# A change to a kernel

A Trainium2 kernel in Tile. Each change is traced through the code before it is run; then its result is given, and at the end why.

## The inputs

From the reference program:

~~~python
D_MODEL = 1024
BATCH = 1
SEQ = 512
DEPTH = 1
N_HEADS = 16
HEAD_DIM = 64
N_KV = 4
HPG = N_HEADS // N_KV
ATTN_DIM = N_HEADS * HEAD_DIM
KV_DIM = N_KV * HEAD_DIM
CMP_BLOCK = 32
CMP_STRIDE = 16
CMP_HIDDEN = 256
SEL_BLOCK = 64
N_SEL = 16
WINDOW = 512
Q_BLOCK = 128
FORCE_BONUS = 1e4
LRU_WIDTH = 1024
LRU_BLOCKS = 16
LRU_BW = LRU_WIDTH // LRU_BLOCKS
CONV_W = 4
LRU_C = 8.0
D_FF = -(-8 * D_MODEL // 768) * 256
IN_DIM = ATTN_DIM + 6 * KV_DIM + 3 * N_HEADS + 2 * LRU_WIDTH + 2 * D_MODEL
EPS = 1e-6
kernel_name = "hybrid_nsa_rglru_gated_block"
~~~

The reference program's inputs, by name, type and shape:

~~~text
x: float32 [1, 512, 1024]
norm1_g: float32 [1, 1024]
w_in: float32 [1, 1024, 6704]
q_norm_g: float32 [1, 64]
k_norm_g: float32 [1, 3, 64]
cmp_pos_k: float32 [1, 32, 64]
cmp_w1_k: float32 [1, 32, 64, 256]
cmp_b1_k: float32 [1, 256]
cmp_w2_k: float32 [1, 256, 64]
cmp_b2_k: float32 [1, 64]
cmp_pos_v: float32 [1, 32, 64]
cmp_w1_v: float32 [1, 32, 64, 256]
cmp_b1_v: float32 [1, 256]
cmp_w2_v: float32 [1, 256, 64]
cmp_b2_v: float32 [1, 64]
conv_w: float32 [1, 4, 1, 1024]
conv_b: float32 [1, 1024]
lru_wa: float32 [1, 16, 64, 64]
lru_ba: float32 [1, 1024]
lru_wi: float32 [1, 16, 64, 64]
lru_bi: float32 [1, 1024]
lru_lambda: float32 [1, 1024]
w_o_attn: float32 [1, 1024, 1024]
w_o_lru: float32 [1, 1024, 1024]
w_out: float32 [1, 1024, 1024]
norm2_g: float32 [1, 1024]
w_gate: float32 [1, 1024, 2816]
w_up: float32 [1, 1024, 2816]
w_down: float32 [1, 2816, 1024]
~~~

## The kernel

This version passes the check below. Parts that the changes do not touch are left out, as marked.

~~~python
import math
from contextlib import ExitStack
import concourse.bass as bass
import concourse.tile as tile
from concourse import mybir
from concourse._compat import with_exitstack
from concourse.masks import make_identity
F32 = mybir.dt.float32
F32R = mybir.dt.float32r
I32 = mybir.dt.int32
AF = mybir.ActivationFunctionType
OP = mybir.AluOpType
# ... lines 13 to 15 left out
P = 128
T = 512
D = 1024
NT = T // P
KT = D // P
NH = 16
NKV = 4
HD = 64
FF = 2816
FT = FF // P
NCMP = 31
# ... lines 27 to 30 left out
C_LRUX = 2608
C_LRUG = 3632
C_MERGE = 4656
V_N1, V_N2, V_CW, V_CB, V_BA, V_BI, V_LAM, V_QG, V_KG, V_PK, V_PV = (
    0, 8, 16, 48, 56, 64, 72, 80, 81, 84, 100)
NVEC = 116
def cm(name, c0):
    return ("cols", name, ((c0, c0 + P),), 0, KT)
def cols(name, ranges, k0, nk):
    return ("cols", name, ranges, k0, nk)
K_COLS = ((1536, 1792), (2048, 2304))
# ... lines 42 to 49 stand in the diff
    L += [("diag", "lru_wa"), ("diag", "lru_wi"), cm("w_in", C_LRUX + P)]
    for c in range(2, 8):
        L += [cm("w_in", C_LRUG + P * c), cm("w_in", C_LRUX + P * c)]
    L += [("w2",)]
    L += [cm("w_in", 1024 + P * c) for c in range(4)]
    for c in range(N_EARLY):
        L += [cm("w_in", C_MERGE + P * c)]
        L += [("w1", "cmp_w1_" + "kv"[j // 4], j % 4) for j in w1_after(c)]
    L += [cols("w_in", K_COLS, 2 * c, 2) for c in range(4)]
    for h in range(2):
        L += [cols("w_in", ((512 * h, 512 * h + 512),), 2 * c, 2) for c in range(4)]
    L += [cols("w_in", V_COLS, 4 * c, 4) for c in range(2)]
    L += [cols("w_in", VG_COLS, 3 * c, min(3, 8 - 3 * c)) for c in range(3)]
    L += [cm("w_in", C_MERGE + P * c) for c in range(N_EARLY, 16)]
    L += [cm("w_o_lru", P * c) for c in range(8)]
    L += [cm("w_o_attn", P * c) for c in range(8)]
    L += [cols("w_out", ((0, D),), k, 1) for k in range(KT)]
# ... lines 67 to 73 stand in the diff
        return key[4] * sum(b - a for a, b in key[2])
    return 256 if key[0] == "w2" else 1024
@with_exitstack
def hybrid_block_kernel(ctx: ExitStack, tc: tile.TileContext, x: bass.AP, wpk: bass.AP,
                        vecs: bass.AP, rows: bass.AP, out: bass.AP):
    nc = tc.nc
    act, dve, pool, pe = nc.scalar, nc.vector, nc.gpsimd, nc.tensor
    ctx.enter_context(tc.manual_schedule())
    def open_pool(**kw):
        es = ExitStack()
        return es.enter_context(tc.tile_pool(reuse_waits="tile", **kw)), es
    def f(ap):
        return ap.bitcast(F32)
    const, _ = open_pool(name="const", bufs=1)
    ctx.enter_context(_)
    dram = ctx.enter_context(tc.tile_pool(name="spill", bufs=1, space=DRAM))
    hpool, _ = open_pool(name="hpool", bufs=16)
    ctx.enter_context(_)
    keys = weight_chunks()
    offs, o = [], 0
    for key in keys:
        offs.append(o)
        o += P * chunk_cols(key)
    class Weights:
# ... lines 98 to 103 stand in the diff
        def load(self, upto):
            while self.loaded <= min(upto, self.last):
                i = self.loaded
                n = chunk_cols(keys[i])
                pool_ = self.raws[i % len(self.raws)]
                raw = pool_.tile([P, 1024], F32, tag="raw", name="raw", bufs=self.raws.count(pool_))
                nc.sync.dma_start(raw[:, :n], bass.AP(tensor=wpk.tensor, offset=wpk.offset + offs[i],
                                                      ap=[[n, P], [1, n]]))
                self.raw[i] = raw[:, :n]
                self.loaded += 1
        def cut_steps(self, upto, on_hi=None, on_lo=None, n_steps=1):
            while self.cut_ <= min(upto, self.stop - 1, self.last):
# ... lines 116 to 122 stand in the diff
                    hi = pool_.tile([P, 1024], F32R, tag="hi", name="whi")[:, :n]
                    lo = pool_.tile([P, 1024], F32R, tag="lo", name="wlo")[:, :n]
                raw = self.raw.pop(i)
                self.parts[i] = (hi, lo)
                self.cut_ += 1
                for c in range(n_steps):
                    sl = slice(c * n // n_steps, (c + 1) * n // n_steps)
                    (on_hi or act.copy)(hi[:, sl], raw[:, sl])
                    yield
                    eng = on_lo or self.los[i % len(self.los)]
                    eng.tensor_tensor(out=lo[:, sl], in0=raw[:, sl], in1=f(hi[:, sl]), op=OP.subtract)
                    yield
        def cut(self, upto, **kw):
            for _ in self.cut_steps(upto, **kw):
                pass
        def get(self, key, k, ahead=1):
            i = self.used
            assert keys[i] == key, (keys[i], key)
            self.used += 1
            self.cut(i + ahead)
            self.load(i + ahead + self.depth)
            hi, lo = self.parts.pop(i)
            return [w.rearrange("p (k c) -> p k c", k=k) for w in (hi, lo)]
    W = Weights()
    def split(hi, lo, src):
        act.copy(hi, src)
        dve.tensor_tensor(out=lo, in0=src, in1=f(hi), op=OP.subtract)
    def split_scaled(hi, lo, src, g):
        act.activation(hi, src, AF.Copy, scale=g)
        dve.scalar_tensor_tensor(lo, src, g, f(hi), op0=OP.mult, op1=OP.subtract)
    def mm3(acc, a, b, start, stop):
        ah, al = a
        bh, bl = b
        pe.matmul(acc, lhsT=ah, rhs=bh, start=start, stop=False)
        pe.matmul(acc, lhsT=ah, rhs=bl, start=False, stop=False)
        pe.matmul(acc, lhsT=al, rhs=bh, start=False, stop=stop)
    def rsqrt_col(y, ss, scale, pool_, v0=None, w0=-0.5 * EPS):
        w = pool_.tile([P, 1], F32, tag="rcw", name="rcw")
        a = pool_.tile([P, 1], F32, tag="rca", name="rca")
        act.activation(a, ss, AF.Sqrt, bias=eps if v0 is None else v0, scale=scale)
# ... lines 163 to 166 left out
    def rsqrt(y, ss, scale, n, pool_):
        v = pool_.tile([P, n], F32, tag="rsv", name="rsv")
        a = pool_.tile([P, n], F32, tag="rsa", name="rsa")
        act.activation(a, ss, AF.Sqrt, bias=eps, scale=scale)
# ... lines 171 to 175 left out
    def square_sum(src, dump, pool_):
        ss = pool_.tile([P, 1], F32, tag="nss", name="nss")
        act.activation(dump, src, AF.Square, accum_out=ss)
        return ss
    ps, ps_es = open_pool(name="ps", bufs=1, space=PSUM)
    PS = {"dense": 4, "s": 2, "t": 2}
    def bank(tag):
        return ps.tile([P, 512], F32, tag=tag, name="ps_" + tag, bufs=PS[tag])
    lru, lru_es = open_pool(name="lru", bufs=1)
    stage2, _ = open_pool(name="stage2", bufs=2, side="right")
    ctx.enter_context(_)
    stage, stage_es = open_pool(name="stage", bufs=3, side="right")
    five = (stage2, stage, stage, stage2, stage)
    W.stage(five, (stage2, stage2, lru), (dve,), 3)
    xa, xa_es = open_pool(name="xa", bufs=2, side="right")
    xs = [xa.tile([P, D], F32, tag="x", name="xt", bufs=4) for _ in range(NT)]
    vec = const.tile([P, NVEC], F32, name="vec")
# ... lines 193 to 197 left out
    nc.sync.dma_start(vec, vecs)
    W.load(0)
    load_x(2)
    W.load(1)
# ... lines 202 to 215 left out
    xn = lru.tile([P, NT, D], F32, tag="m", name="xn")
# ... lines 217 to 220 left out
    def norm1_t(h, k):
        sl = slice(2 * h * P, 2 * h * P + 2 * P)
        pt = bank("t" if k % 2 else "s")[:, :2 * P]
# ... lines 224 to 226 left out
    def mm_cm(acc, w, acts, sl=slice(0, T), between=None):
        wh, wl = w
# ... lines 229 to 234 left out
        acc = bank(tag)
# ... lines 236 to 245 left out
    def lru_consts():
        dve.tensor_scalar(qg, vec[:, V_QG:V_QG + 1], HD ** -0.5, None, op0=OP.mult)
        lam = vec[:, V_LAM:V_LAM + 8]
        e, s, s2, pz = [const.tile([P, 8], F32, name=f"lam{i}") for i in range(4)]
        dve.tensor_scalar(e, lam, -1.0, None, op0=OP.mult)
        dve.tensor_tensor(out=e, in0=e, in1=lam, op=OP.min)
        act.activation(e, e, AF.Sigmoid, bias=tail)
# ... lines 253 to 269 left out
    live = {}
# ... lines 271 to 278 left out
        live[c] = xc
# ... lines 280 to 282 left out
        live[c] = (live[c], xch, xcl)
# ... lines 284 to 288 left out
        live[c] = (xc, pr, pi)
# ... lines 290 to 299 left out
        act.activation(r, pr, AF.Sigmoid, bias=vec[:, V_BA + c:V_BA + c + 1])
        act.activation(t_, r, AF.Tanh, scale=c4[:, c:c + 1])
        act.activation(e1, r, AF.Sigmoid, bias=tail, scale=c8[:, c:c + 1])
        act.activation(i, pi, AF.Sigmoid, bias=vec[:, V_BI + c:V_BI + c + 1])
# ... lines 304 to 314 left out
    def lru_scan(c):
        dve.tensor_tensor(out=tv[:, c, :], in0=tv[:, c, :], in1=mv[:, c, :], op=OP.mult)
        dve.tensor_tensor_scan(mv[:, c, :], av[:, c, :], tv[:, c, :], 0.0, op0=OP.mult, op1=OP.add)
    def lru_outs(*cs):
        outs = []
        for c in cs:
            lr, hi = lt(F32R), lt(F32R)
# ... lines 322 to 324 left out
        for c, lr, hi in outs:
            dve.tensor_tensor(out=lr, in0=f(lr), in1=f(hi), op=OP.subtract)
            for i, m in enumerate((hi, lr)):
                pool.dma_start(lru_d[c, i], f(m))
    lo_half, hi_half = slice(0, 2 * P), slice(2 * P, T)
    acc3 = [bank("dense") for _ in range(3)]
    def step(u, sl, *ks):
        wh, wl = first[u]
        for k in ks:
            mm3(acc3[u][:, sl], (wh[:, k, :], wl[:, k, :]), [m[:, sl] for m in hT[k]], k == 0, k == KT - 1)
    norm1_rows(0)
    norm1_rows(1)
    W.cut(0, on_lo=pool)
    for k in range(KT):
        norm1_t(0, k)
    first = [W.get(cm("w_in", C_LRUG), KT, ahead=0)]
    W.cut(1)
    norm1_rows(2)
    first.append(W.get(cm("w_in", C_LRUX), KT, ahead=0))
    norm1_rows(3)
    W.cut(2)
    W.cut(3, on_lo=pool)
    first.append(W.get(cm("w_in", C_LRUG + P), KT, ahead=0))
# ... lines 348 to 356 left out
    W.cut(4)
# ... lines 358 to 360 left out
    wa = W.get(("diag", "lru_wa"), 8, ahead=0)
    wi = W.get(("diag", "lru_wi"), 8, ahead=1)
    act.copy(gg[:, 0, :], acc3[0])
    lru_conv(0, acc3[1])
    accx = proj_cm(cm("w_in", C_LRUX + P), ahead=1)
    lru_parts(0)
    lru_gates(0)
    for _ in consts:
        pass
    act.copy(gg[:, 1, :], acc3[2])
    for c in range(2, 8):
        accg = proj_cm(cm("w_in", C_LRUG + P * c), ahead=1)
        lru_coeffs(c - 2)
        lru_conv(c - 1, accx)
        accx = proj_cm(cm("w_in", C_LRUX + P * c), ahead=1)
        lru_parts(c - 1)
        if c == 7:
            W.cut(W.used + 1)
        lru_gates(c - 1)
        act.copy(gg[:, c, :], accg)
        if c == 5:
            lru_roots(0, 2)
        elif c == 7:
            lru_roots(4)
        for j in {6: (0, 1), 7: (2, 3)}.get(c, ()):
            lru_scan(j)
        if c == 3:
            pool.iota(dm, pattern=[[-1, 512]], base=384, channel_multiplier=1,
                      allow_small_or_imprecise_dtypes=True)
            pool.iota(cd, pattern=[[P, NT], [-16, 32]], base=-31, channel_multiplier=1,
# ... lines 391 to 396 left out
    xa_es.close()
    bc, bc_es = open_pool(name="bc", bufs=2, side="right")
    bc2, bc2_es = open_pool(name="bc2", bufs=2, side="right")
    kvp = bc2.tile([P, 2, NKV, 256], F32, name="kvp", bufs=1)
    rowt = bc.tile([P, 640], F32, name="rowt", bufs=1)
    nc.sync.dma_start(rowt, rows[:, :640])
    def kv_evac(j, acc, copy):
        for gg2 in range(2):
            for par in range(2):
                o_ = kvp[par * 64:par * 64 + 64, j // 2, 2 * (j % 2) + gg2, :]
                i_ = acc[gg2 * 64:gg2 * 64 + 64, :].rearrange("p (u e) -> p u e", e=2)[:, :, par]
                copy(o_, i_)
    w2 = W.get(("w2",), 4, ahead=2)
    acck = [proj_cm(cm("w_in", 1024), ahead=2)]
# ... lines 411 to 414 left out
    acck.append(proj_cm(cm("w_in", 1024 + P), ahead=2))
    lru_gates(7)
    kv_evac(0, acck[0], act.copy)
    lru_scan(4)
    acck.append(proj_cm(cm("w_in", 1024 + 2 * P), ahead=2))
    kv_evac(1, acck[1], act.copy)
    lru_coeffs(7)
    def merge_gate(c, pool_, acc, **kw):
        mt = pool_.tile([P, T], F32, tag="mt", name="mt", **kw) if pool_ else lt()
        act.activation(mt, acc, AF.Tanh, scale=0.5)
        (nc.sync if pool_ else pool).dma_start(mg_d[c], mt)
# ... lines 426 to 432 stand in the diff
                          in1=pos[:, :, None, None].to_broadcast([P, 8, NKV, NCMP]), op=OP.add)
    def blocks_split(kv, v):
        blk[kv, v] = hi, lo = [bc2.tile([P, 8, P], F32R, tag="blk" + m, name="blk" + m) for m in "hl"]
        split(hi, lo, shifted.rearrange("p j g n -> p j (g n)"))
    def hidden_gelu(kv, hid):
        hx = hxt[:, 256 * kv:256 * kv + 256]
        hu = bc.tile([P, 256], F32, tag="hu", name="hu", bufs=1)
        dve.tensor_tensor(out=hx, in0=hid, in1=rowt[:, 256 * kv:256 * kv + 256], op=OP.add)
        dve.tensor_tensor(out=hu, in0=hx, in1=hx, op=OP.mult)
        dve.tensor_scalar(hu, hu, 0.044715, 1.0, op0=OP.mult, op1=OP.add)
        dve.tensor_tensor(out=hu, in0=hu, in1=hx, op=OP.mult)
# ... lines 444 to 446 left out
    def hidden_t(hx):
        pt = bank("t")[:, :256]
# ... lines 449 to 451 left out
        hl = bc.tile([P, 256], F32R, tag="hl", name="hl", bufs=1)
        split_scaled(hh, hl, pt, 0.5)
        return hh, hl
    def second_layer(kv, hp):
        pc = bank("t")[:, :HD]
        for j in range(2):
            mm3(pc, [m[:, j * P:(j + 1) * P] for m in hp], [m[:, 2 * kv + j, :] for m in w2], j == 0, j == 1)
        kc = bc.tile([P, HD], F32, tag="kc", name="kc")
        dve.tensor_tensor(out=kc, in0=pc, in1=rowt[:, 512 + HD * kv:512 + HD * (kv + 1)], op=OP.add)
# ... lines 461 to 469 left out
    def cmp_keys_t(kc2):
        pt = bank("t")[:, :P]
        pe.transpose(pt, kc2, ident)
        spots = [m[:, 96:].rearrange("p (g n) -> p g n", n=P)[:, :, :32] for m in kpad]
        split_scaled(*spots, pt.rearrange("p (g n) -> p g n", n=32),
                     vec[:, V_KG:V_KG + 1])
    def cmp_values(kc):
        vc = bc.tile([P, P], F32R, tag="vc", name="vc", bufs=1)
        split(vc[:, :HD], vc[:, HD:], kc)
        return vc
    def cmp_values_place(vc):
        for h in range(NH):
# ... lines 482 to 488 stand in the diff
    kv_evac(2, acck[2], act.copy)
    acc = None
    for c in range(N_EARLY):
        prev, acc = acc, proj_cm(cm("w_in", C_MERGE + P * c), ahead=2)
        if c == 5:
            lru_outs(6, 7)
        if c:
            merge_gate(c - 1, None, prev)
        if c == 0:
# ... lines 498 to 505 stand in the diff
            if cc == 0:
                hid[kv] = bank("s")[:, :256]
            for jj in range(4):
                mm3(hid[kv], [m[:, 4 * (n % 2) + jj, :] for m in blk[kv, cc // 2]],
                    [w[:, jj, :] for w in (wh, wl)], cc == 0 and jj == 0, cc == 3 and jj == 3)
        W.cut(W.used + 1)
        W.load(W.used + 4)
        if c == 3:
# ... lines 514 to 528 stand in the diff
            hxs = [hidden_gelu(kv, hid[kv]) for kv in range(2)]
            lru_es.close()
            vpool, v_es = open_pool(name="vpool", bufs=1)
            kpool, k_es = open_pool(name="kpool", bufs=16)
            vst = vpool.tile([P, 2, NT, NKV, P], F32R, name="vst")
            vcx = vpool.tile([P, NH, P], F32R, name="vcx")
            kpad = [vpool.tile([P, 96 + NKV * P], F32R, name=f"kpad{i}") for i in range(2)]
            gates = vpool.tile([P, NT, 48], F32, name="gates")
            gcmp = vpool.tile([P, NT, NH], F32, name="gcmp")
            for m in (vcx, *kpad):
                pool.memset(f(m), 0.0)
    bc2_es.close()
    qpool, q_es = open_pool(name="qpool", bufs=16)
    bt, bt_es = open_pool(name="bt", bufs=2, side="right")
    def tm_keys(ranges, step):
        return [cols("w_in", ranges, k, min(step, KT - k)) for k in range(0, KT, step)]
    def square_rows(src):
        ss = bt.tile([P, NT, 8], F32, tag="hss", name="hss")
        for t in range(NT):
            sq = bc.tile([P, 512], F32, tag="hx", name="sq", bufs=1)
            act.activation(sq, src[:, t, :], AF.Square)
            dve.tensor_reduce(ss[:, t, :], sq.rearrange("p (h d) -> p h d", d=HD), AX.X, OP.add)
        box["ss"] = ss
    def scale_rows(src):
        y = bt.tile([P, NT * 8], F32, tag="hsy", name="hsy")
        rsqrt(y, box["ss"].rearrange("p t h -> p (t h)"), 1.0 / HD, NT * 8, bt)
        for t in range(NT):
            v = src[:, t, :].rearrange("p (h d) -> p h d", d=HD)
            dve.tensor_tensor(out=v, in0=v, in1=y[:, 8 * t:8 * t + 8, None].to_broadcast([P, 8, HD]),
                              op=OP.mult)
    def pair_transpose(src, c):
        pt = bank("t")
        for t in range(NT):
            pe.transpose(pt[:, t * P:(t + 1) * P], src[:, t, c * P:(c + 1) * P], ident)
        return pt
    kst, qst = {}, {}
    def key_stacks(kn, c):
        br, gp2 = divmod(c, 2)
        gain = vec[:, V_KG + 1 + br:V_KG + 2 + br]
        pt = pair_transpose(kn, c)
        rows_ = [(slice(r0, r0 + HD), slice(HD - r0, P - r0)) for r0 in (0, HD)]
        stacks = [[kpool.tile([P, T], F32R, tag="k", name="k" + m) for m in "hl"] for _ in rows_]
        for (_, kl), (_, other) in zip(stacks, rows_):
            pool.memset(f(kl[other]), 0.0)
        for (kh, _), (r, _) in zip(stacks, rows_):
            act.activation(kh[r], pt[r], AF.Copy, scale=gain[r])
        for (kh, kl), (r, _) in zip(stacks, rows_):
            dve.scalar_tensor_tensor(kl[r], pt[r], gain[r], f(kh[r]), op0=OP.mult, op1=OP.subtract)
        for i, ((kh, kl), (r, other)) in enumerate(zip(stacks, rows_)):
            dve.tensor_copy(kh[other], f(kh[r]))
            kst[br, 2 * gp2 + i] = (kh, kl)
    def query_stacks(qn, c, h0):
        pt = pair_transpose(qn, c)
        todo = []
        for p0 in (0, HD):
            h = h0 + 2 * c + p0 // HD
            r0 = HD * (h // 4 % 2)
            src, r, other = slice(p0, p0 + HD), slice(r0, r0 + HD), slice(HD - r0, P - r0)
            q = qst[h] = qpool.tile([P, T], F32R, tag="q", name="q")
            act.activation(q[r], pt[src], AF.Copy, scale=qg[src])
            todo.append((q, src, r, other))
        for q, src, r, other in todo:
            dve.scalar_tensor_tensor(q[other], pt[src], qg[src], f(q[r]), op0=OP.mult, op1=OP.subtract)
    def value_stacks(br, t, acc):
        src = acc[:, :256].rearrange("p (g d) -> p g d", d=HD)
        split(vst[:, br, t, :, :HD], vst[:, br, t, :, HD:], src)
    cycle = ["dense"] * 4 + ["s"] * 2
    n_acc = 0
    def proj_tm(ranges, step, n, between):
        nonlocal n_acc
        accs = []
        for _ in range(NT):
            accs.append(bank(cycle[n_acc % 6])[:, :n])
            n_acc += 1
        k = 0
        for c, key in enumerate(tm_keys(ranges, step)):
            w = W.get(key, key[4], ahead=2)
            for t, acc in enumerate(accs):
                for kk in range(key[4]):
                    mm3(acc, [m[:, t * P:(t + 1) * P] for m in hT[k + kk]], [m[:, kk, :] for m in w],
                        k + kk == 0, k + kk == KT - 1)
# ... lines 610 to 613 left out
    W.stop = keys.index(cm("w_in", C_MERGE + P * N_EARLY))
    kn, qn0 = [bt.tile([P, NT, 512], F32, tag="big", name="kqn") for _ in range(2)]
    box = {}
    def between_k(c):
        if c == 1:
            box["h"] = hidden_t(hxs[0])
        elif c == 2:
            box["k"] = cmp_keys(second_layer(0, box["h"]))
            box["h"] = hidden_t(hxs[1])
        elif c == 3:
            cmp_keys_t(box["k"])
            box["v"] = cmp_values(second_layer(1, box["h"]))
    def between_q(src, stacks):
# ... lines 627 to 636 left out
        for t, acc in enumerate(accs):
# ... lines 638 to 658 left out
    for t, acc in enumerate(accs):
        value_stacks(0, t, acc)
    accs = proj_tm(VG_COLS, 3, 304, between_vg)
    for t, acc in enumerate(accs):
# ... lines 663 to 673 left out
    at, at_es = open_pool(name="attn", bufs=2, side="right")
# ... lines 675 to 678 left out
    aT, pcx, bias, accs, probs, stat, pvs, pts = {}, {}, {}, {}, {}, {}, {}, {}
    cstate = {}
    def head_bias(h):
        bias[h] = at.tile([P, 512], F32, tag="bias", name="bias")
        pool.tensor_scalar(bias[h], dm, -slopes[h], 1.0, op0=OP.mult, op1=OP.mult)
    def cmp_scores(g):
        acc = bank("s")
# ... lines 686 to 691 left out
        acc = cstate[g]
# ... lines 693 to 697 left out
        pt = bank("t")
# ... lines 699 to 702 left out
        pt = cstate[g].rearrange("p (t i n) -> p t i n", i=4, n=32)
# ... lines 704 to 717 left out
        sc, _ = cstate[g]
# ... lines 719 to 733 left out
        sc, _ = cstate.pop(g)
        pt = bank("t")
# ... lines 736 to 740 left out
        pt = cstate[g]
# ... lines 742 to 745 left out
        pt, pch = cstate.pop(g)
# ... lines 747 to 753 left out
        acc = accs[h, br, t] = bank("s")[:, :n]
        lq = qst[h][:, t * P:(t + 1) * P]
        pe.matmul(acc, lhsT=lq, rhs=kh[:, :n], start=True, stop=False)
        pe.matmul(acc, lhsT=lq, rhs=kl[:, :n], start=False, stop=True)
# ... lines 758 to 765 left out
        act.activation(p, p, AF.Exp, bias=stat[h][:, 0, br, t:t + 1], scale=-1.0,
                       accum_out=stat[h][:, 1, br, t:t + 1])
# ... lines 768 to 776 left out
    def probs_t(h, gi):
        pt = bank("t")
        o_ = 0
# ... lines 780 to 789 left out
        pt, ph = pts[h, gi]
# ... lines 791 to 798 left out
    def values(h, gi):
        ph, pl = pts.pop((h, gi))
        o_ = 0
# ... lines 802 to 833 left out
    def lru_load(k):
        pool_, tag = (kpool, "k") if k < 3 else (hpool, "h")
        parts = [pool_.tile([P, T], F32R, tag=tag, name="l" + m) for m in "hl"]
# ... lines 837 to 842 left out
        acc = bank("dense")
# ... lines 844 to 850 left out
        for _ in box["cuts"]:
            pass
        return acc
    def filler():
        for c in range(N_EARLY, 16):
# ... lines 856 to 859 left out
            later.append(lambda c=c, acc=acc: merge_gate(c, at, acc, bufs=1))
        for c in range(8):
# ... lines 862 to 867 left out
            pool_, tag = (hpool, "h") if c < 6 else (kpool, "k")
            u = pool_.tile([P, T], F32, tag=tag, name="u")
            later.append(lambda u=u, m=box["m"], acc=acc: dve.scalar_tensor_tensor(u, m, 1.0, acc, op0=OP.add, op1=OP.mult))
            ml.append(u)
# ... lines 872 to 888 left out
    order = [(h, br, t) for h in range(NH) for br in range(2) for t in range(NT)]
# ... lines 890 to 895 left out
    scores(*order[0])
    lag = None
    pend = []
    for n in range(8 * NH + 9):
        H, j = divmod(n, 8)
        h = H - 1
        if n + 1 < len(order):
            scores(*order[n + 1])
        if H < NH:
            row_max(*order[n])
        if j in (0, 4) and 4 <= n <= 8 * NH:
            normalize((n - 4) // 8, 1 - j // 4)
        if lag is not None:
# ... lines 909 to 912 left out
        new = T_AT.get(j) if 0 <= h < NH else None
        if new is not None:
# ... lines 915 to 919 left out
        if H < NH:
            exponent(*order[n])
            if j == 3 and H + 1 < NH:
                head_bias(H + 1)
        if new is not None:
# ... lines 925 to 930 left out
        if new is not None:
            pend.append((n + (3 if new == 0 else 2), h, new))
        while pend and pend[0][0] <= n:
            _, h_, g_ = pend.pop(0)
# ... lines 935 to 939 left out
    for _ in fill:
# ... lines 941 to 943 left out
    for c in range(8):
        mt = gate_tile(c, tag="lr")
        acc = proj_cm(cm("w_o_attn", P * c), [aT[k] for k in range(8)], tag="s", ahead=1)
        dve.scalar_tensor_tensor(mt, mt, 1.0, acc, op0=OP.add, op1=OP.mult)
        dve.tensor_tensor(out=mt, in0=mt, in1=ml[c], op=OP.add)
        hi = hpool.tile([P, T], F32R, tag="h", name="mh")
        lo = hpool.tile([P, T], F32R, tag="h", name="ml")
        split_scaled(hi, lo, mt, 0.5)
        mT.append((hi, lo))
    at_es.close()
    q_es.close()
    k_es.close()
    v_es.close()
# ... lines 957 to 964 stand in the diff
    ctx.enter_context(_)
    h2p, h2_es = open_pool(name="h2p", bufs=1)
    sp, sp_es = open_pool(name="sums", bufs=2)
    ps, _ = open_pool(name="ps_ffn", bufs=8, space=PSUM)
    ctx.enter_context(_)
    PS.clear()
    PS.update(b=8)
    ring = (stage2, stage3, stage3, stage2, stage3)
    first_key = keys.index(cm("w_gate", 0))
    W.stage(ring, (stage2, stage2), (dve,))
    W.last = first_key - 1
    x2_d = dram.tile([NT, P, D], F32, name="x2_d")
    def half(name="t"):
        return fp.tile([P, 512], F32, tag="t", name=name)
    halves = (slice(0, 512), slice(512, D))
    gain2 = [half("gain2") for _ in halves]
    for sl, g in zip(halves, gain2):
        nc.sync.dma_start(g, rows[:, 640 + sl.start:640 + sl.stop])
    x2, xn2, sums, acc = {}, {}, {}, {}
    def x2_load(t):
        x2[t] = sp.tile([P, D], F32, tag="S", name="x2")
        nc.sync.dma_start(x2[t], x[t * P:(t + 1) * P, :])
    def norm2_sums(t):
        xn2[t] = [ga.tile([P, 512], F32, tag="g", name="xn2") for _ in halves]
        ss, v0, w0 = [fp.tile([P, 2], F32, tag="n" + m, name="n" + m, bufs=2) for m in "svw"]
        for h, sl in enumerate(halves):
            v = x2[t][:, sl]
# ... lines 992 to 997 left out
    def x2_store(t):
        nc.sync.dma_start(x2_d[t], x2.pop(t))
# ... lines 1000 to 1007 left out
    h2q = [[h2p.tile([P, 4, T], F32R, name=f"h2{m}{b}") for m in "hl"] for b in range(2)]
    h2T = [[m[:, k % 4, :] for m in h2q[k // 4]] for k in range(KT)]
    h2 = {f"T{i}": [h2p.tile([P, 4, 2 * P], F32R, name=f"h2{m}t{i}") for m in "hl"] for i in range(1, 5)}
    h2.update({f"B{i + 1}{j + 1}": [m[:, :, 256 * j:256 * j + 256] for m in h2q[i]] for i in range(2) for j in range(2)})
    bs, ts = {}, {}
    def block(n, t, src):
        sl = slice((t % 2) * P, (t % 2) * P + P)
        split(*[m[:, :, sl] for m in h2[n]], src.rearrange("p (k n) -> p k n", n=P))
    def norm2_t(t):
        pt = [bank("b") for _ in range(2)]
        for b in range(2):
            for kk in range(4):
                pe.transpose(pt[b][:, kk * P:(kk + 1) * P], xn2[t][b][:, kk * P:(kk + 1) * P], ident)
        if t < 2:
            block("B11", t, pt[0])
            block("B21", t, pt[1])
            bs[t] = pt
# ... lines 1025 to 1030 stand in the diff
        ts[t] = [t1, t2]
    def keep_blocks(t):
        for i in range(2):
            d = half("b")
            act.copy(d, bs[t][i])
            bs[t][i] = d
    def late_sums(t):
        for i in range(2):
            d = hpool.tile([P, 512], F32, tag="h", name="t34")
            dve.tensor_tensor(out=d, in0=ts[t][1], in1=bs[t - 2][i], op=OP.add)
            ts[t].append(d)
# ... lines 1042 to 1046 left out
    B_OF = {1: "B11", 2: "B21", 3: "B22", 4: "T4", 5: "T1", 6: "T2", 7: "T3"}
    SUMS = {"S1": ("A21", OP.add, "A22"), "S2": ("A11", OP.subtract, "S1"),
            "S3": ("A21", OP.subtract, "A11"), "S4": ("A12", OP.add, "S2")}
    NO = FT // 2
    seq = [(o, p) for o in range(NO) for p in ((1, 5, 2, 6, 7, 3, 4) if o else (-1, -2, -3, -4))]
    S, parts, raws = {}, {}, {}
    def two(a):
        return a.rearrange("p (n c) -> p n c", n=2)
    def raw_load(j):
        o, i = divmod(j, 2)
        if o < NO:
            raws[o, i] = rp.tile([P, 2, 1024], F32, tag="raw", name="raw2")
            for n in range(2):
                nc.sync.dma_start(raws[o, i][:, n, :],
                                  bass.AP(tensor=wpk.tensor, offset=wpk.offset + offs[first_key + 2 * j + n],
                                          ap=[[1024, P], [1, 1024]]))
    def a_of(o, name):
        if name[0] == "S":
            return two(S[o, name])
        return raws[o, int(name[1]) - 1][:, :, 512 * (int(name[2]) - 1):512 * int(name[2])]
    def adds(s):
        if s < len(seq) and A_OF.get(seq[s][1], "A")[0] == "S":
            o, p = seq[s]
            name = A_OF[p]
            S[o, name] = S[o, "S2"] if p == 3 else sp.tile([P, 1024], F32, tag="S", name="S")
            a, op, b = SUMS[name]
# ... lines 1073 to 1078 stand in the diff
            pool_ = ring[(first_key + s) % 5]
            hi = pool_.tile([P, 1024], F32R, tag="hi", name="whi")
            lo = pool_.tile([P, 1024], F32R, tag="lo", name="wlo")
            parts[s] = (hi, lo)
            if p < 0:
                split(hi, lo, raws[o, (-p - 1) // 2][:, (-p - 1) % 2, :])
            else:
                split(two(hi), two(lo), a_of(o, A_OF[p]))
            if p in (-2, -4, 4):
                raw_load(2 * o + (3 if p == -2 else 4))
    def product(s):
        hi, lo = parts.pop(s)
        p = seq[s][1]
        b = bank("b")
        bh, bl = h2[B_OF[p]]
        for n in range(2):
            for k in range(4):
                sl = slice(512 * n + k * P, 512 * n + k * P + P)
                mm3(b[:, 256 * n:256 * n + 256], (hi[:, sl], lo[:, sl]), (bh[:, k, :], bl[:, k, :]), k == 0, k == 3)
        return b
    graw = {}
    def g_tile(i):
        if i not in graw:
            pool_, tag = (hpool, "h") if i < 16 else (ga, "g")
            graw[i] = dm if i == FT - 1 else pool_.tile([P, T], F32, tag=tag, name="g")
        return graw[i]
    todo = []
    def gated(i, gate, up, sl=slice(0, T)):
        sg = half("sg")[:, sl]
        act.activation(sg, gate, AF.Silu)
        g = g_tile(i)[:, sl]
        todo.append(lambda: dve.tensor_tensor(out=g, in0=sg, in1=up, op=OP.mult))
    def do_later():
        while todo:
            todo.pop(0)()
    lo_half, hi_half = slice(0, 256), slice(256, 512)
    banks, held = {}, {}
    def post(s):
        o, p = seq[s]
        def add(out, q, u):
            dve.tensor_tensor(out=out, in0=two(banks[q]), in1=two(held[u]), op=OP.add)
        def corner(i, j, q, u):
            c = half("c")
            add(two(c), q, u)
            gated(2 * o + i, c[:, :256], c[:, 256:], (lo_half, hi_half)[j])
        if p == 1:
            held[1] = half("u1")
            act.copy(held[1], banks[1])
        elif p == 2:
            corner(0, 0, 2, 1)
        elif p == 6:
            held[2], held[4] = half("u2"), half("u4")
            add(two(held[2]), 6, 1)
            add(two(held[4]), 5, 2)
        elif p == 7:
            held[3] = half("u3")
            add(two(held[3]), 7, 2)
            corner(1, 1, 5, 3)
        elif p == 3:
            corner(0, 1, 3, 4)
        elif p == 4:
            corner(1, 0, 4, 3)
    def step(s):
        banks[seq[s][1]] = product(s)
        adds(s + AHEAD + 1)
        prep(s + AHEAD)
# ... lines 1145 to 1147 left out
    for t in range(NT):
        acc[t] = [bank("b") for _ in range(2)]
    def out_mm(t, k, w):
        for h in range(2):
            mm3(acc[t][h], [m[:, t * P:(t + 1) * P] for m in mT[k]],
# ... lines 1153 to 1156 left out
    for k in range(KT - late):
        w = W.get(cols("w_out", ((0, D),), k, 1), 1, ahead=2)
        if 1 < k:
            raw_load(k - 2)
        for t in range(NT):
            out_mm(t, k, w)
    ws = [W.get(cols("w_out", ((0, D),), k, 1), 1, ahead=late - 1 - i) for i, k in enumerate(range(KT - late, KT))]
    prep(0)
    prep(1)
    for t in range(NT):
        for k in range(late):
# ... lines 1168 to 1173 stand in the diff
        norm2_sums(t)
        if t in (1, 2):
            x2_store(t - 1)
            x2_load(t + 1)
        if t == 1:
            norm2_root(1)
            norm2_scale(1)
        elif t == 2:
# ... lines 1182 to 1192 stand in the diff
    uacc = []
    def unit(n, sl, between=None):
        w = [m.rearrange("p (k c) -> p k c", k=KT) for m in parts[n]]
        for k in range(KT):
            if between and k == KT // 2:
                between()
            mm3(uacc[n][:, sl], (w[0][:, k, :], w[1][:, k, :]), [m[:, sl] for m in h2T[k]], k == 0, k == KT - 1)
    for n in range(4):
        uacc.append(bank("b"))
# ... lines 1202 to 1208 stand in the diff
    adds(5)
    for n in range(4):
        unit(n, hi_half)
        if n == 0:
            prep(5)
            sum_parts(2)
        elif n == 1:
            prep(6)
            sum_parts(3)
            gated(0, uacc[0], uacc[1])
        elif n == 2:
# ... lines 1220 to 1224 left out
    W.used = W.cut_ = W.loaded = first_key + 2 * FT
    W.last = len(keys) - 1
    gT = {}
    def down_parts(i):
        if i < 2:
            hi, lo = [fp.tile([P, T], F32R, tag="t", name="g" + m) for m in "hl"]
        else:
            pool_, tag = (gb, "gb") if i < 16 else (hpool, "h")
            hi, lo = [pool_.tile([P, T], F32R, tag=tag, name="g" + m) for m in "hl"]
        split(hi, lo, graw.pop(i))
        gT[i] = (hi, lo)
    for s in range(4, len(seq)):
        step(s)
        left = len(seq) - 1 - s
        if left == 4:
            W.load(W.used + 1)
        elif left == 2:
            W.cut(W.used)
            do_later()
            down_parts(0)
        elif left == 1:
            W.cut(W.used + 1)
            do_later()
            down_parts(1)
    post(len(seq) - 1)
# ... lines 1250 to 1286 stand in the diff
    w = {k: a[k][0] for k in a if k != "x"}
    parts = []
    for key in weight_chunks():
        if key[0] == "cols":
            _, name, ranges, k0, nk = key
            m = w[name][k0 * P:(k0 + nk) * P]
            m = np.concatenate([m[:, i:j] for i, j in ranges], axis=1)
            parts.append(m.reshape(nk, P, -1).transpose(1, 0, 2))
        elif key[0] == "diag":
            m = np.zeros((P, 8, P), np.float32)
            for b in range(16):
                r = HD * (b % 2)
                m[r:r + HD, b // 2, r:r + HD] = w[key[1]][b]
            parts.append(m)
        elif key[0] == "w1":
            m = w[key[1]].reshape(16, P, 256)[4 * key[2]:4 * key[2] + 4]
            parts.append(m.transpose(1, 0, 2))
        else:
            m = np.stack([w["cmp_w2_" + s].reshape(2, P, HD) for s in "kv"])
            parts.append(m.transpose(2, 0, 1, 3))
    wpk = np.concatenate([np.ascontiguousarray(p).reshape(-1) for p in parts])
# ... lines 1308 to 1321 left out
def kernel(**inputs):
# ... lines 1323 to 1327 left out
    for name, a in _pack(inputs).items():
        arrays[f"in_{name}_dram"] = a
        args.append(nc.dram_tensor(f"in_{name}_dram", a.shape, mybir.dt.from_np(a.dtype),
                                   kind="ExternalInput").ap())
    args.append(nc.dram_tensor("out_0_dram", (T, D), F32, kind="ExternalOutput").ap())
# ... lines 1333 to 1336 left out
~~~

## The check

Each version is built for the chip and then run in the instruction-level simulator with its race detector on. The run must end, and the outputs must be finite and agree with the reference within bounds. A version can fail by a data race, a semaphore race, a deadlock, NaN or inf, wrong values, a read of memory that it has not written, or a refusal by the build. The simulator fills memory that was never written with NaN and refuses most reads of bytes that still belong to an earlier tile. Tile gives a tile its slot at its first write; tiles of one tag take their slots in the order in which the code first writes them, while other ready work may be reordered; a deadlock over slots is found when the kernel is built. The race detector takes semaphore waits and drains, with what follows from them, as order. Queue order serves between TensorE's matmuls and transposes, except in the row-tile case below; on another engine it does not order a compute instruction's write after an earlier compute instruction's read, whatever the distance. It also counts as data races, when nothing orders them, two engines on one PSUM bank and 32-partition quadrant, reads included; two matmuls from different row tiles of one tiling mode into one bank and quadrant; and two Pool instructions in which different Q7 cores both read or both write the same 16 partitions, the cores being counted from each operand's start partition. A wait on an engine's compute instruction covers its earlier compute instructions. Most reads of SBUF or PSUM bytes last written under another tensor's name are refused, padding included.

## Change 1, to the kernel above

~~~diff
--- before.py
+++ after.py
@@ -42,8 +42,11 @@
 V_COLS = ((1792, 2048),)
 VG_COLS = ((2304, 2608),)
 N_EARLY = 6
+STRASSEN = (2, 4, 6, 8)
 def w1_after(c):
     return [c] if c < 4 else [2 * c - 4, 2 * c - 3]
+def down_cols(h):
+    return ((256 * h, 256 * h + 256), (512 + 256 * h, 768 + 256 * h))
 def weight_chunks():
     L = []
     L += [cm("w_in", C_LRUG), cm("w_in", C_LRUX), cm("w_in", C_LRUG + P)]
@@ -67,7 +70,7 @@
     for f in range(FT):
         L += [cm("w_gate", P * f), cm("w_up", P * f)]
     for h in range(2):
-        L += [cols("w_down", ((512 * h, 512 * h + 512),), 2 * c, 2) for c in range(FT // 2)]
+        L += [cols("w_down", down_cols(h), 2 * c, 2) for c in range(FT // 2)]
     return L
 def chunk_cols(key):
     if key[0] == "cols":
@@ -98,6 +101,7 @@
         def __init__(self):
             self.loaded, self.cut_, self.used, self.stop = 0, 0, 0, len(keys)
             self.last = len(keys) - 1
+            self.shift = 0
             self.raw, self.parts = {}, {}
         def stage(self, pools, raws, los, depth=2):
             self.pools, self.raws, self.los, self.depth = pools, raws, los, depth
@@ -116,7 +120,7 @@
                 i = self.cut_
                 self.load(i)
                 n = chunk_cols(keys[i])
-                pool_ = self.pools[i % len(self.pools)]
+                pool_ = self.pools[(i + self.shift) % len(self.pools)]
                 if keys[i][0] == "w2":
                     hi, lo = [self.pools[1].tile([P, n], F32R, tag=m, name=m, bufs=1) for m in ("w2h", "w2l")]
                 else:
@@ -426,7 +430,13 @@
     shifted = bc2.tile([P, 8, NKV, 32], F32, name="shifted", bufs=1)
     pool.memset(shifted[:, :, :, NCMP:], 0.0)
     blk = {}
-    def blocks_add(kv, v):
+    def blocks_add(kv, v, on_act=False):
+        if on_act:
+            src = kvp[:, kv].rearrange("p g (n j) -> p j g n", j=8)
+            for j in range(8):
+                o = (V_PK, V_PV)[kv] + 8 * v + j
+                act.activation(shifted[:, j, :, :NCMP], src[:, j, :, v:v + NCMP], AF.Identity, bias=vec[:, o:o + 1])
+            return
         pos = vec[:, (V_PK, V_PV)[kv] + 8 * v:(V_PK, V_PV)[kv] + 8 * v + 8]
         dve.tensor_tensor(out=shifted[:, :, :, :NCMP],
                           in0=kvp[:, kv].rearrange("p g (n j) -> p j g n", j=8)[:, :, :, v:v + NCMP],
@@ -482,7 +492,7 @@
             g_, i_ = divmod(h, 4)
             pool.tensor_copy(vcx[32 * i_:32 * i_ + 32, h, :], f(vc[32 * g_:32 * g_ + 32, :]))
     hid = [None, None]
-    blocks_add(0, 0)
+    blocks_add(0, 0, on_act=True)
     blocks_split(0, 0)
     acck.append(proj_cm(cm("w_in", 1024 + 3 * P), ahead=2))
     lru_scan(5)
@@ -498,8 +508,12 @@
             kv_evac(3, acck[3], act.copy)
             blocks_add(0, 1)
             blocks_split(0, 1)
+        if c == 2:
+            blocks_add(1, 0)
         if c in (2, 4):
             blocks_split(1, c // 2 - 1)
+        if c in (2, 3):
+            lru_scan(4 + c)
         for n in w1_after(c):
             kv, cc = divmod(n, 4)
             wh, wl = W.get(("w1", "cmp_w1_" + "kv"[kv], cc), 4, ahead=int(n in (7, w1_after(c)[-1])))
@@ -514,15 +528,13 @@
             W.stage(five, (stage2, stage2), (dve,))
         if c == 0:
             lru_roots(6)
-        if c in (1, 3):
-            blocks_add(1, c // 2)
+        if c == 3:
+            blocks_add(1, 1, on_act=True)
         if c in (1, 2):
             for j in (4 * c - 4, 4 * c - 2):
                 act.activation(gg[:, j:j + 2, :], gg[:, j:j + 2, :], AF.Gelu_apprx_tanh)
         if 2 <= c < 5:
             lru_outs(2 * c - 4, 2 * c - 3)
-        if c in (1, 2):
-            lru_scan(5 + c)
         if c == 5:
             merge_gate(5, None, acc)
             hxt = bc.tile([P, 512], F32, tag="hx", name="hx", bufs=1)
@@ -957,8 +969,7 @@
     ps_es.close()
     stage3, _ = open_pool(name="stage3", bufs=3, side="right")
     ctx.enter_context(_)
-    rp, _ = open_pool(name="rawpairs", bufs=3, side="right")
-    ctx.enter_context(_)
+    rp, rp_es = open_pool(name="rawpairs", bufs=3, side="right")
     ga, _ = open_pool(name="ga", bufs=5)
     ctx.enter_context(_)
     fp, _ = open_pool(name="fp", bufs=8)
@@ -1025,6 +1036,9 @@
             return
         block("B12", t, pt[0])
         block("B22", t, pt[1])
+        bs[t] = pt
+    def first_sums(t):
+        pt = bs.pop(t)
         t1, t2 = [hpool.tile([P, 512], F32, tag="h", name="t12") for _ in range(2)]
         dve.tensor_tensor(out=t1, in0=pt[0], in1=bs[t - 2][0], op=OP.subtract)
         dve.tensor_tensor(out=t2, in0=t1, in1=pt[1], op=OP.subtract)
@@ -1073,6 +1087,14 @@
             dve.tensor_tensor(out=a_of(o, name), in0=a_of(o, a), in1=a_of(o, b), op=op)
             if p == 3:
                 raw_load(2 * o + 3)
+    def prep_hi(s):
+        hi, lo = parts[s] = [ring[(first_key + s) % 5].tile([P, 1024], F32R, tag=m, name="w" + m) for m in ("hi", "lo")]
+        o, p = seq[s]
+        act.copy(hi, raws[o, (-p - 1) // 2][:, (-p - 1) % 2, :])
+    def prep_lo(s):
+        hi, lo = parts[s]
+        o, p = seq[s]
+        dve.tensor_tensor(out=lo, in0=raws[o, (-p - 1) // 2][:, (-p - 1) % 2, :], in1=f(hi), op=OP.subtract)
     def prep(s):
         if s < len(seq):
             o, p = seq[s]
@@ -1168,6 +1190,8 @@
             if t == 3 and k == late - 1:
                 norm2_t(1)
             out_mm(t, KT - late + k, ws[k])
+        if t == 3:
+            prep_hi(2)
         if t == 1:
             norm2_root(0)
             norm2_scale(0)
@@ -1182,11 +1206,10 @@
             norm2_root(2)
             norm2_t(0)
             norm2_scale(2)
-    prep(2)
     norm2_root(3)
     norm2_scale(3)
-    for t in range(2):
-        keep_blocks(t)
+    prep_lo(2)
+    keep_blocks(0)
     for t in (2, 3):
         x2_store(t)
     AHEAD = 3
@@ -1202,7 +1225,11 @@
         unit(n, lo_half, {1: lambda: norm2_t(2), 2: lambda: norm2_t(3)}.get(n))
         if n == 1:
             prep(3)
-    prep(4)
+            keep_blocks(1)
+            first_sums(2)
+        elif n == 2:
+            prep(4)
+            first_sums(3)
     for t in (2, 3):
         late_sums(t)
     sum_parts(1)
@@ -1250,37 +1277,129 @@
     do_later()
     sp_es.close()
     h2_es.close()
+    rp_es.close()
     gb, _ = open_pool(name="gb", bufs=28)
     ctx.enter_context(_)
-    def wkey(name, h, c):
-        return cols(name, ((512 * h, 512 * h + 512),), 2 * c, 2)
+    gs, _ = open_pool(name="gsums", bufs=2)
+    ctx.enter_context(_)
+    gs2, _ = open_pool(name="gsums2", bufs=2, side="right")
+    ctx.enter_context(_)
+    NG = FT // 2
+    base = W.used
+    Q4 = slice(0, 256), slice(256, 512)
+    gS, wT = {}, {}
+    def quarters(a):
+        return a.rearrange("p (q c) -> p q c", q=4)
+    def g_sums(c):
+        s = gs2.tile([P, 1024], F32, tag="s", name="gs", bufs=1)
+        e, o = graw[2 * c], graw[2 * c + 1]
+        (a11, a21), (a12, a22) = [[m[:, q] for q in Q4] for m in (e, o)]
+        s1, s2, s3, s4 = [s[:, 256 * q:256 * q + 256] for q in range(4)]
+        dve.tensor_tensor(out=s1, in0=a21, in1=a22, op=OP.add)
+        dve.tensor_tensor(out=s3, in0=a11, in1=a21, op=OP.subtract)
+        dve.tensor_tensor(out=s2, in0=s1, in1=a11, op=OP.subtract)
+        dve.tensor_tensor(out=s4, in0=a12, in1=s2, op=OP.subtract)
+        pool_ = (gs, gs, gs2, gs2)[STRASSEN.index(c)]
+        hi, lo = [pool_.tile([P, 1024], F32R, tag="g" + m, name="gs" + m, bufs=2) for m in "hl"]
+        split(hi, lo, s)
+        gS[c] = hi, lo
+    def w_prep(n):
+        if n >= 2 * NG or base + n < W.cut_:
+            return
+        if n % NG not in STRASSEN:
+            W.cut(base + n)
+            return
+        W.load(base + n)
+        raw = W.raw.pop(base + n)
+        b11, b12, b21, b22 = [raw[:, 256 * q:256 * q + 256] for q in range(4)]
+        t = gs2.tile([P, 1024], F32, tag="t", name="wt", bufs=1)
+        t1, t2, t3, t4 = [t[:, 256 * q:256 * q + 256] for q in range(4)]
+        pairs = []
+        for src in (raw, t):
+            pool_ = W.pools[(base + n + W.shift) % 5]
+            hi, lo = [pool_.tile([P, 1024], F32R, tag=m, name="w" + m) for m in ("hi", "lo")]
+            if src is t:
+                dve.tensor_tensor(out=t1, in0=b12, in1=b11, op=OP.subtract)
+                dve.tensor_tensor(out=t3, in0=b22, in1=b12, op=OP.subtract)
+                dve.tensor_tensor(out=t2, in0=b22, in1=t1, op=OP.subtract)
+                dve.tensor_tensor(out=t4, in0=b21, in1=t2, op=OP.subtract)
+            else:
+                W.shift += 1
+            split(hi, lo, src)
+            pairs.append((hi, lo))
+        wT[n] = pairs
+        W.cut_ += 1
+    def seven(n, R, Q, first, last):
+        c = n % NG
+        e, o = gT[2 * c], gT[2 * c + 1]
+        sh, sl = gS[c]
+        (bh, bl), (th, tl) = wT.pop(n)
+        def a(m, off):
+            return lambda i: [v[:, off + i * P:off + i * P + P] for v in m]
+        S = (sh, sl)
+        for p, lhs, w, q in ((1, a(e, 0), (bh, bl), 0), (2, a(o, 0), (bh, bl), 2), (3, a(S, 768), (bh, bl), 3),
+                             (5, a(S, 0), (th, tl), 0), (6, a(S, 256), (th, tl), 1), (7, a(S, 512), (th, tl), 2),
+                             (4, a(o, 256), (th, tl), 3)):
+            rhs = [v[:, 256 * q:256 * q + 256] for v in w]
+            for i in range(2):
+                if p in R:
+                    mm3(R[p][:, Q4[i]], lhs(i), rhs, first and i == 0, last and i == 1)
+                else:
+                    mm3(Q[i + 2 * (p == 4)][:, Q4[p == 3]], lhs(i), rhs, False, False)
+    def add(out, a, b):
+        dve.tensor_tensor(out=out, in0=a, in1=b, op=OP.add)
+    def columns(d, h):
+        return d.rearrange("p (b q) -> p b q", b=2)[:, :, 256 * h:256 * h + 256]
     for h in range(2):
-        tiles = [(t, 0, 512) for t in range(NT)]
-        if h:
-            tiles[-1:] = [(NT - 1, 0, 256), (NT - 1, 256, 512)]
-        acc = [bank("b") for _ in tiles]
-        for c in range(FT // 2):
-            wh, wl = W.get(wkey("w_down", h, c), 2, ahead=2)
-            if h == 0:
-                for i in range(2 * c + 2, min(2 * c + 4, FT)):
-                    down_parts(i)
-            last = c == FT // 2 - 1
-            order = [(kk, i) for i in range(len(tiles)) for kk in range(2)] if last else \
-                    [(kk, i) for kk in range(2) for i in range(len(tiles))]
-            if c == FT // 2 - 3:
+        spare = [bank("b") for _ in range(4)]
+        Q = [bank("b") for _ in range(4)]
+        if h == 0:
+            Q, spare = spare, Q
+        R = dict(zip((1, 5, 6, 7), spare))
+        u = {}
+        for c in range(NG):
+            n = h * NG + c
+            w_prep(n + 1)
+            w_prep(n + 2)
+            W.load(base + n + 4)
+            if h == 0 and c + 1 < NG:
+                if c + 1 in STRASSEN:
+                    g_sums(c + 1)
+                for i in (2 * c + 2, 2 * c + 3):
+                    if i not in gT:
+                        down_parts(i)
+            if c in STRASSEN:
+                seven(n, R, Q, c == STRASSEN[0], c == STRASSEN[-1])
+            else:
+                wh, wl = [m.rearrange("p (k c) -> p k c", k=2) for m in W.parts.pop(base + n)]
+                ends = c == NG - 1
+                order = [(kk, t) for t in range(NT) for kk in range(2)] if ends else \
+                        [(kk, t) for kk in range(2) for t in range(NT)]
+                for kk, t in order:
+                    k = 2 * c + kk
+                    mm3(Q[t], [m[:, t * P:(t + 1) * P] for m in gT[k]], (wh[:, kk, :], wl[:, kk, :]),
+                        k == 0, k == FT - 1)
+            if c == NG - 3:
                 xr = [half("xr") if t < 1 else ga.tile([P, 512], F32, tag="g", name="xr") for t in range(NT)]
                 for t in range(NT):
-                    nc.sync.dma_start(xr[t], x2_d[t, :, 512 * h:512 * h + 512])
-            for kk, i in order:
-                k = 2 * c + kk
-                t, n0, n1 = tiles[i]
-                mm3(acc[i][:, :n1 - n0], [m[:, t * P:(t + 1) * P] for m in gT[k]],
-                    (wh[:, kk, n0:n1], wl[:, kk, n0:n1]), k == 0, k == FT - 1)
-        for (t, n0, n1), a in zip(tiles, acc):
-            o_ = xr[t][:, n0:n1]
-            n = 512 * h
-            dve.tensor_tensor(out=o_, in0=o_, in1=a[:, :n1 - n0], op=OP.add)
-            nc.sync.dma_start(out[t * P:(t + 1) * P, n + n0:n + n1], o_)
+                    nc.sync.dma_start(two(xr[t]), columns(x2_d[t], h))
+            if c == STRASSEN[-1]:
+                u[1], u[2], u[4] = [half("u") for _ in range(3)]
+                act.copy(u[1], R[1])
+                add(u[2], R[6], u[1])
+                add(u[4], R[5], u[2])
+                add(u[2], R[7], u[2])
+            elif c == STRASSEN[-1] + 1:
+                for i in range(2):
+                    add(xr[i][:, Q4[0]], xr[i][:, Q4[0]], u[1][:, Q4[i]])
+                    add(xr[i][:, Q4[1]], xr[i][:, Q4[1]], u[4][:, Q4[i]])
+                    add(xr[2 + i][:, Q4[0]], xr[2 + i][:, Q4[0]], u[2][:, Q4[i]])
+                add(u[2], R[5], u[2])
+                for i in range(2):
+                    add(xr[2 + i][:, Q4[1]], xr[2 + i][:, Q4[1]], u[2][:, Q4[i]])
+        for t in range(NT):
+            add(xr[t], xr[t], Q[t])
+            nc.sync.dma_start(columns(out[t * P:(t + 1) * P, :], h), two(xr[t]))
 def _pack(inputs):
     import numpy as np
     a = {k: np.asarray(v) for k, v in inputs.items()}
~~~

### Trace

1. Hunks in order.
 - `STRASSEN`, `down_cols`, `weight_chunks`: w_down chunks take two 256-column ranges.
 - `self.shift` is added to the ring index in `cut_steps`.
 - `blocks_add` gains an ACT form; its calls and `lru_scan(6)`, `(7)` move; touches `shifted`, `kvp`, `vec`, tv/mv/av.
 - `rp` leaves ctx and is closed by hand.
 - `norm2_t` is split into `first_sums`; `keep_blocks`, `prep(2)` and `prep(4)` move; touches tag "b", fp "t", hpool "h", ring slots.
 - The down loop is rewritten: pools gs and gs2, `w_prep`, `seven`, banks Q and R, halves u, xr, out columns.

2. Weights. `down_cols(0)` is (0,256),(512,768), so `chunk_cols` = 2 × 512 = 1024, as before. `_pack` concatenates to [256,512] and reshapes to p,k,c. The raw quarters are therefore k-tile 0 left and right, then k-tile 1 left and right: b11, b12, b21, b22, as `w_prep` names them.

3. `blocks_add(0, 0, on_act=True)`. Input `src[:, j, :, 0:31]` and output `shifted[:, j, :, :31]` are both [P,4,31]; the bias column V_PK+8v+j matches the DVE form. kvp[:,0] comes from kv_evac 0 and 1, both emitted earlier. Does padding stay unwritten? `pool.memset(shifted[:, :, :, NCMP:], 0.0)` covers column 31. `blocks_add(1, 0)` at c=2 follows kv_evac(2) and kv_evac(3) and precedes `blocks_split(1, 0)`; `blocks_add(1, 1)` at the end of c=3 precedes the split at c=4.

4. Scans. `lru_scan(4 + c)` gives 6 at c=2 and 7 at c=3. `lru_roots(6)` ran at c=0, and `lru_outs(6, 7)` runs at c=5, after both. The bodies of the roots and outs are partly left out; the visible order is kept.

5. Is `prep_hi(2)` equal to the first half of `prep(2)`? seq[2] has p=-3, so the raw is raws[0,1][:,0,:], and p=-3 is not among (-2,-4,4), so no raw_load is lost. It sits in the t loop after the k loop at t=3, so every `out_mm` on `ws` is already emitted before the ring slot is reused. `lo` is first written by `prep_lo(2)`, before prep(3), so the tag order holds. prep(3) issues raw_load(4), whose slot held raws[0,1]; its readers, prep_hi, prep_lo and prep(3), all come earlier.

6. Banks in norm2. bs[0] and bs[1] hold four. `keep_blocks(0)` frees two. uacc[0], uacc[1] and norm2_t(2) add four, eight at worst even if bs[0] were still held. After unit(1), `keep_blocks(1)` and `first_sums(2)` release bs[1] and pt(2). unit(2) and norm2_t(3) then need three, with two held. `first_sums(2)` reads bs[0], already a half; `first_sums(3)` reads bs[1], copied at n=1. Each DVE sum has one PSUM input. `late_sums` comes after both. prep(4) has p=1 and issues no load.

7. Space. `rp` was 3 × 8 KiB = 24 KiB on the right, last opened there. gs2 holds s 4, t 4, gh 2×4, gl 2×4 = 24 KiB: equal. On the left, h2p is 4×8 + 8×4 = 64 KiB and sp is 2×4 = 8 KiB, 72 in all. gb is 28×2 = 56 KiB and gs is 2×(4+4) = 16 KiB, 72 in all. In bytes: 73728 against 73728, and 24576 against 24576. Nothing grows.

8. Ring. The last prep is s=73; base is first_key+44 ≡ first_key+74 mod 5, so the sequence continues. In ring positions, chunk 0:0, 1:1, 2:2 and 3, 3:4, 4:5 and 6, 5:7, 6:8 and 9. At c=2, w_prep(4) takes positions 5 and 6, reusing 0 and 1, whose matmuls came at c=0 and 1. At c=4, positions 8 and 9 reuse 3 and 4, chunks 2 and 3, done. After the raw pair `W.shift += 1` moves t and all later chunks by one. At c=10, w_prep(12) skips no index, and n=13 at h=1 repeats with 13 % 11 = 2.

9. Raw slots: two. At trip c, `W.load(base + n + 4)` takes the slots of chunks c+1 and c+2, whose raw readers were emitted by the two w_prep calls just above. No load waits for a reader issued after it in this loop.

10. Algebra. s1=A21+A22, s2=s1−A11, s3=A11−A21, s4=A12−s2; t1=B12−B11, t2=B22−t1, t3=B22−B12, t4=B21−t2. Products: 1 A11·b11, 2 A12·b21, 3 s4 (offset 768)·b22, 5 s1·t1, 6 s2·t2, 7 s3·t3, 4 A22·t4. Product 2 goes to C11, 3 to C12, and 4, with its sign already turned, to C21 = Q[2+i] left. u[2]=P1+P6, u[4]=u[2]+P5, u[2]+=P7 for C21, then +P5 for C22. These match Winograd's scheme.

11. PSUM flags. Could the right half of R lack a start? For c=2, i=0 starts and i=1 has start False. The Trainium skill's PSUM page says a first matmul clears the bits of the whole bank in its quadrants, and a matmul without it overwrites where the bit is clear, so i=1 overwrites. No second start occurs in R. Q starts over all 512 columns at k==0 (c=0 is plain), and Strassen trips add. Only columns Q4[1] of R carry stop; the page says that flag has no observable effect.

12. Bank conflicts. At c=8 ACT and DVE read R while PE goes on in Q, in separate tiles. h=1 writes Q first at n=11, then R at n=13; R of h=0 was last read at c=9, and the Q tiles at the end of h=0. Either slot choice only waits on instructions already issued.

13. fp "t": gT[0] and gT[1] hold four, xr[0] one, u three: eight of eight. Earlier halves are dead by then, and those of h=0 by h=1, with slots taken from the free pool. ga "g": by c=8 down_parts has released 16 to 19, leaving four of five slots free for three xr tiles. `g_sums(c+1)` runs before `down_parts` pops graw.

14. Output. `two(xr[t])` and `columns(...)` are both [P,2,256]; h=0 and h=1 cover columns 0–255 with 512–767, and 256–511 with 768–1023. x2_d is read with the same view.

15. Weighing: no fault was found. The riskiest new access is the R half written with no start of its own, closed by `first and i == 0` clearing the whole bank; next is the exactly full fp "t". A pass is forecast.

Verdict before the run: it passes the check (chance of passing: 82 in 100).

### Result

The version passed the check.

## Why change 1 passed

A near version deadlocked:

~~~text
DeadlockException: Deadlock detected!
Tile gsh_9701 (needed by I-9703, InstTensorCopy from kernel.py::153) is waiting for a slot of tag 'gh' of pool 'gsums2' (bufs=1); all of that tag's slots are held by gsh_9589.
Tile raw_9741 (needed by I-9742, InstDMACopy from kernel.py::115) is waiting for a slot of tag 'raw' (without tag= or offset=, a tile's tag is its name) of pool 'stage2' (bufs=2); all of that tag's slots are held by raw_9638, raw_9694.
If the tiles on a line above must be live at the same time, raise bufs= for their tag or give some of them another tag.
  line 1445, in kernel: with _tile.TileContext(nc) as tc:
~~~

From that version to this one:

~~~diff
--- before.py
+++ after.py
@@ -44,5 +44,4 @@
 N_EARLY = 6
 STRASSEN = (2, 4, 6, 8)
-GS_BUFS = (2, 1)
 def w1_after(c):
     return [c] if c < 4 else [2 * c - 4, 2 * c - 3]
@@ -432,5 +431,11 @@
     pool.memset(shifted[:, :, :, NCMP:], 0.0)
     blk = {}
-    def blocks_add(kv, v):
+    def blocks_add(kv, v, on_act=False):
+        if on_act:
+            src = kvp[:, kv].rearrange("p g (n j) -> p j g n", j=8)
+            for j in range(8):
+                o = (V_PK, V_PV)[kv] + 8 * v + j
+                act.activation(shifted[:, j, :, :NCMP], src[:, j, :, v:v + NCMP], AF.Identity, bias=vec[:, o:o + 1])
+            return
         pos = vec[:, (V_PK, V_PV)[kv] + 8 * v:(V_PK, V_PV)[kv] + 8 * v + 8]
         dve.tensor_tensor(out=shifted[:, :, :, :NCMP],
@@ -488,5 +493,5 @@
             pool.tensor_copy(vcx[32 * i_:32 * i_ + 32, h, :], f(vc[32 * g_:32 * g_ + 32, :]))
     hid = [None, None]
-    blocks_add(0, 0)
+    blocks_add(0, 0, on_act=True)
     blocks_split(0, 0)
     acck.append(proj_cm(cm("w_in", 1024 + 3 * P), ahead=2))
@@ -504,6 +509,10 @@
             blocks_add(0, 1)
             blocks_split(0, 1)
+        if c == 2:
+            blocks_add(1, 0)
         if c in (2, 4):
             blocks_split(1, c // 2 - 1)
+        if c in (2, 3):
+            lru_scan(4 + c)
         for n in w1_after(c):
             kv, cc = divmod(n, 4)
@@ -520,6 +529,6 @@
         if c == 0:
             lru_roots(6)
-        if c in (1, 3):
-            blocks_add(1, c // 2)
+        if c == 3:
+            blocks_add(1, 1, on_act=True)
         if c in (1, 2):
             for j in (4 * c - 4, 4 * c - 2):
@@ -527,6 +536,4 @@
         if 2 <= c < 5:
             lru_outs(2 * c - 4, 2 * c - 3)
-        if c in (1, 2):
-            lru_scan(5 + c)
         if c == 5:
             merge_gate(5, None, acc)
@@ -1294,5 +1301,5 @@
         dve.tensor_tensor(out=s4, in0=a12, in1=s2, op=OP.subtract)
         pool_ = (gs, gs, gs2, gs2)[STRASSEN.index(c)]
-        hi, lo = [pool_.tile([P, 1024], F32R, tag="g" + m, name="gs" + m, bufs=GS_BUFS[pool_ is gs2]) for m in "hl"]
+        hi, lo = [pool_.tile([P, 1024], F32R, tag="g" + m, name="gs" + m, bufs=2) for m in "hl"]
         split(hi, lo, s)
         gS[c] = hi, lo
~~~

The easiest place to break was the lifetime of the S-sum tiles. `g_sums` runs only when `h == 0`, but `seven` reads `gS[c]` with `c = n % NG`, in both passes over `h`, and nothing pops `gS`. All four hi/lo pairs must therefore live from their writing in h=0 to the second pass's `seven`. `pool_ = (gs, gs, gs2, gs2)[STRASSEN.index(c)]` puts chunks 2 and 4 in `gs`, 6 and 8 in `gs2`; `bufs=2` gives each pair its own slot.

The near version had `GS_BUFS = (2, 1)`, so `gs2` got one slot. The message names `gsh_9701` waiting for tag 'gh', held by `gsh_9589`. Counting ids through the loop (24 matmuls in a plain trip, 42 in `seven`) makes these chunk 8's and chunk 6's sums, an inference. Chunk 6's last reader comes in h=1, on PE behind `seven` for chunk 8, which needs the tile that waits: a cycle. The raw line is likely a consequence: `raw_9741` (chunk 12) needs a slot held by chunks 10 and 11, whose cuts on ACT come after the blocked copy I-9703.

The rule comes from the code and the message: a tag needs a slot for each tile that must be live at once. The diff's other edits, not run apart, touch neither tag.

On a chip. No chip run of this version is shown, and a pass in the simulator leaves that open.

The trace in hindsight. The forecast was right, but no step asked how long `gS` lives. Step 7 counted two slots of gh and gl as bytes only, and step 8 followed h=1 for the weights without noting that the S sums are read again there.

Step 9 is false: "takes the slots of chunks c+1 and c+2", with readers in "the two w_prep calls just above". The slots fit c=0 only, where chunks 3 and 4 are loaded. The readers fit no trip: `w_prep(n + 1)` always returns at once, and chunk 1 was cut before the loop. From c=1 each trip loads one chunk, n+4, into chunk n+2's slot, until the chunks run out. Its conclusion stands.

Step 4 rests partly on left-out bodies, as it said; step 5's claim that raw_load(4) takes the slot of raws[0,1] rests on `late`, which is not printed. The pass settles the doubts on PSUM starts, tag "t" slots and space for the simulator and build only.

To carry over. When a two-pass loop fills a table in the first pass and reads it again in the second, count every entry of a tag as live until its second-pass reader, and compare that with `bufs`.
